# A change to a kernel

A Trainium2 kernel in raw Bass for eight cores. Each change is traced through the code before it is run; then its result is given, and at the end why.

## The inputs

From the reference program:

~~~python
D_MODEL = 1024
BATCH = 1
SEQ = 1024
DEPTH = 1
M_HEADS = 4
M_HEAD_DIM = 128
M_WIDTH = M_HEADS * M_HEAD_DIM
M_CONV = 4
M_CHUNK = 64
A_HEADS = 8
A_NOPE = 64
A_ROPE = 32
A_V = 64
A_QK = A_NOPE + A_ROPE
A_Q_RANK = 256
A_KV_RANK = 128
A_WIDTH = A_HEADS * A_V
ROPE_THETA = 10000.0
Q_BLOCK = 128
D_FF = ((8 * D_MODEL + 3 * 256 - 1) // (3 * 256)) * 256
NORM_EPS = 1e-6
IN_SIZES = (M_WIDTH, M_WIDTH, M_WIDTH, M_WIDTH, M_HEADS, M_HEADS,
            A_Q_RANK, A_KV_RANK, A_ROPE, D_MODEL, D_MODEL)
D_IN = sum(IN_SIZES)
kernel_name = "hybrid_mlstm_mla_gated_block"
_drawn_inputs = setup_inputs
def setup_inputs(seed: int = 0) -> dict:
    key = jax.random.key(seed)
    ks = jax.random.split(key, 24)
    f32 = jnp.float32
    nrm = lambda k, shape, s: jax.random.normal(k, shape, f32) * s
    gain = lambda k, shape: 1.0 + 0.02 * jax.random.normal(k, shape, f32)
    L = DEPTH
    x = jax.random.normal(ks[0], (BATCH, SEQ, D_MODEL), f32)
    c = jax.random.normal(ks[1], (BATCH, D_MODEL), f32)
    offs = jax.random.randint(ks[2], (BATCH, 1), 0, 1024, dtype=jnp.int32)
    positions = (offs + jnp.arange(SEQ, dtype=jnp.int32)[None, :]).astype(jnp.int32)
    return {
        "x": x,
        "c": c,
        "positions": positions,
        "w_ada": nrm(ks[3], (L, D_MODEL, 6 * D_MODEL), 0.5 * D_MODEL ** -0.5),
        "b_ada": nrm(ks[4], (L, 6 * D_MODEL), 0.02),
        "g_mix": gain(ks[5], (L, D_MODEL)),
        "w_in": nrm(ks[6], (L, D_MODEL, D_IN), D_MODEL ** -0.5),
        "conv_w": nrm(ks[7], (L, M_CONV, 2 * M_WIDTH), M_CONV ** -0.5),
        "conv_b": nrm(ks[8], (L, 2 * M_WIDTH), 0.02),
        "b_igate": nrm(ks[9], (L, M_HEADS), 0.1),
        "b_fgate": jnp.linspace(3.0, 6.0, M_HEADS, dtype=f32)[None, :] + nrm(ks[10], (L, M_HEADS), 0.1),
        "g_mhead": gain(ks[11], (L, M_WIDTH)),
        "g_q_lat": gain(ks[12], (L, A_Q_RANK)),
        "w_uq": nrm(ks[13], (L, A_Q_RANK, A_HEADS * A_QK), A_Q_RANK ** -0.5),
        "g_kv_lat": gain(ks[14], (L, A_KV_RANK)),
        "w_ukv": nrm(ks[15], (L, A_KV_RANK, A_HEADS * (A_NOPE + A_V)), A_KV_RANK ** -0.5),
        "w_branch_m": nrm(ks[16], (L, M_WIDTH, D_MODEL), M_WIDTH ** -0.5),
        "w_branch_a": nrm(ks[17], (L, A_WIDTH, D_MODEL), A_WIDTH ** -0.5),
        "w_out": nrm(ks[18], (L, D_MODEL, D_MODEL), D_MODEL ** -0.5),
        "g_ffn": gain(ks[19], (L, D_MODEL)),
        "w_ffn_in": nrm(ks[20], (L, D_MODEL, 2 * D_FF), D_MODEL ** -0.5),
        "w_ffn_out": nrm(ks[21], (L, D_FF, D_MODEL), D_FF ** -0.5),
        "g_final": gain(ks[22], (D_MODEL,)),
    }
def setup_inputs(seed=0):
    import zlib
    import numpy as np
    out = dict(_drawn_inputs(seed))
    spreads = {}
    factors = {'b_ada': 3.092,
     'g_mix': 8.0,
     'conv_b': 193.711,
     'b_igate': 64.0,
     'g_mhead': 30.894,
     'g_q_lat': 8.0,
     'w_uq': 3.002,
     'g_kv_lat': 8.0,
     'g_ffn': 8.0,
     'g_final': 23.348}
    for name, (base, spread) in spreads.items():
        noise = np.random.default_rng([zlib.crc32(name.encode()), seed]).standard_normal(out[name].shape)
        drawn = base * np.exp(spread * noise) if base else spread * noise
        out[name] = __import__('jax').numpy.asarray(drawn.astype(out[name].dtype))
    for name, factor in factors.items():
        out[name] = (out[name] * factor).astype(out[name].dtype)
    return out
~~~

## The kernel

This version passes the check below. Parts that the changes do not touch are left out, as marked.

~~~python
from contextlib import ExitStack
import numpy as np
import concourse.bass as bass
from concourse import mybir
F32, F32R, I32 = mybir.dt.float32, mybir.dt.float32r, mybir.dt.int32
ALU, ACT, AX = mybir.AluOpType, mybir.ActivationFunctionType, mybir.AxisListType
P = 128
BANK = 512
CORES = 8
S = 1024
D = 1024
NC = S // P
OWN = NC - 1
KT = D // P
MH, MD = 4, 128
MW = MH * MD
CONV = 4
VA = MD + 2
AH, NOPE, ROPE, AV = 8, 64, 32, 64
AQK = NOPE + ROPE
QR, KVR = 256, 128
AW = AH * AV
FF = ((8 * D + 3 * 256 - 1) // (3 * 256)) * 256
FT = FF // P
EPS = 1e-6
NEG = -1e30
HALO = P + CONV
C_K, C_V, C_O, C_I, C_F = MW, 2 * MW, 3 * MW, 4 * MW, 4 * MW + MH
C_QL = C_F + MH
C_KVL = C_QL + QR
C_KR = C_KVL + KVR
C_GATE = C_KR + ROPE
LKR, LF, LI, LW = KVR, KVR + ROPE, KVR + ROPE + MH, KVR + ROPE + 2 * MH
PW = 1024
P_KM, P_LV, P_V, P_QM, P_QL, P_OM, P_G, P_BM, P_BA, P_OUT, P_FI = 0, 4, 7, 11, 15, 17, 21, 37, 41, 45, 53
FB = FF // 256
P_FO = P_FI + 4 * FB
NPANEL = P_FO + FT
LVW, LVK, VW = LW + MD, 3, (MH - 1) * MD
RAW, XP, XRAW, SLOTS = 4, 4, 8, 4
NADA = 6 * KT
def run(first, n):
    return tuple(range(first, first + n))
def ada(first, n):
    return run(NPANEL + first, n)
LOAD_X = (*ada(0, 2), P_KM, *ada(2, 2))
LOAD_KEYS = (*ada(4, 2), P_KM + 1, *ada(6, 4), P_KM + 2, *ada(10, 2), P_KM + 3, *ada(12, 4))
XPIECES = KT // 2
PIECES = ((0, 0, 1), (1, 0, 1), (0, 1, 2), (1, 1, 2), *((k, 0, 2) for k in range(2, KT)))
POOL_LOW = tuple(n for n, (k, _, _) in enumerate(PIECES) if k in (3, 5, 7))
POOL_PANELS = run(P_KM + 1, 3)
LOAD_VALUES = (*run(P_LV, 3), *ada(16, 2), P_V, *run(P_QM, 4), *run(P_QL, 2), *ada(18, 4), P_V + 1, P_V + 2, *ada(22, 3), P_V + 3, *ada(25, 3),
               *run(P_OM, 4), *run(P_G, 4))
LOAD_GATES = (*run(P_G + 4, 4), *ada(28, 2), *run(P_G + 8, 4), *ada(30, 2))
LOAD_LAST_GATES = (*run(P_G + 12, 4), *ada(32, 2), *run(P_BM, 2))
LOAD_BRANCH = (*ada(34, 2), P_BM + 2, *ada(36, 2), P_BM + 3, *ada(38, 6), *run(P_BA, 4))
LOAD_TAIL = (*ada(44, 4), *run(P_OUT, NPANEL - P_OUT))
LOADS = ((run(0, RAW + XP), LOAD_X + LOAD_KEYS + LOAD_VALUES + LOAD_GATES), (run(0, RAW), LOAD_LAST_GATES),
         (run(0, RAW) + run(RAW + XP, XRAW), LOAD_BRANCH + LOAD_TAIL))
def places():
    where, last, turns, position = {}, {}, {}, 0
    for slots, loads in LOADS:
        for n in loads:
            slot = min(slots, key=lambda i: last[i][0] if i in last else -1)
            where[n] = (slot, turns.get(slot, 0), last[slot][1] if slot in last else None)
            last[slot] = (position, n)
            turns[slot] = turns.get(slot, 0) + 1
            position += 1
    return where
COLS = {}
# ... lines 71 to 73 left out
NCOLS = sum(n for _, n in COLS.values())
R_MH, R_BG = 0, MW
NROWS = R_BG + 2 * MH
K_ID, K_TMASK, K_TRIS, K_TRII, K_INV = 0, P, 2 * P, 3 * P, 4 * P
K_GMASK = K_INV + ROPE // 2
K_VALID, K_QVALID = K_GMASK + NC, K_GMASK + 2 * NC
NCONST = K_QVALID + HALO
VORDER = (3, 4, 5, 6, 7, 0, 1, 2)
WHERE = places()
SCALE = AQK ** -0.5
HALVES = (slice(0, BANK), slice(BANK, D))
TURN = (6.28125, 1.93500518798828125e-3, 3.0192172958656e-7)
MAGIC = 1.5 * 2.0 ** 23
# ... lines 87 to 104 left out
    def __init__(self, eng, sem, n=0):
        self.eng, self.sem, self.n = eng, sem, n
    def then(self, ins):
        ins.then_inc(self.sem, 1)
        self.n += 1
        return ins
    def wait(self):
        self.eng.wait_ge(self.sem, self.n)
def col(m, name, n=0):
    return m.cols[:, COLS[name][0] + n:COLS[name][0] + n + 1]
def kn(ap, k):
    return ap.rearrange("p (k n) -> p k n", k=k)
def bc(ap, n):
    return ap.unsqueeze(2).broadcast_to([ap.shape[0], ap.shape[1], n])
def width(n):
    return LVK * LVW if P_LV <= n < P_V else 2 * VW if P_V <= n < P_QM else PW
def raw(m, n):
    slot, w = WHERE[n][0], width(n)
    return m.raw[:, slot, 0:w] if slot < RAW else m.xp[:, slot - RAW, 0:w] if slot < RAW + XP else m.xraw[:, slot - RAW - XP, 0:w]
def landed(eng, m, n):
    slot, turn, _ = WHERE[n]
    earlier = 1 if RAW + XP <= slot < RAW + XP + 2 * XPIECES else 0
    eng.wait_ge(m.raw_landed[slot], 16 * (turn + earlier + 1))
def whole(n):
    return P_QM <= n < P_BM
def nth(n):
    return n if n < P_QM else n - (P_BM - P_QM)
def load(sp, m, n):
    slot, _, last = WHERE[n]
    if last is not None:
        if whole(last):
            sp.wait_ge(m.raw_used, last - P_QM + 1)
        elif last >= NPANEL:
            sp.wait_ge(m.ada_done, last - NPANEL + 1)
        else:
            sp.wait_ge(m.w_lo, nth(last) + 1)
    src = m.io.w_ada[n - NPANEL] if n >= NPANEL else m.io.panels[n, :, 0:width(n)]
    sp.dma_start(raw(m, n), src).then_inc(m.raw_landed[slot], 16)
def ada_dot(dve, m, i):
    w = raw(m, NPANEL + i)
    landed(dve, m, NPANEL + i)
    dve.scalar_tensor_tensor(out=w, in0=w, scalar=1.0, in1=m.csil[:, :], op0=ALU.mult, op1=ALU.mult,
                             accum_out=m.ada[:, i:i + 1]).then_inc(m.ada_done, 1)
def split_hi(act, m, n):
    landed(act, m, n)
    if nth(n) >= SLOTS:
        act.wait_ge(m.w_used, nth(n) - SLOTS + 1)
    act.activation(m.whi[:, nth(n) % SLOTS, 0:width(n)], raw(m, n), ACT.Copy).then_inc(m.w_hi, 1)
def split_lo(dve, m, n):
    dve.wait_ge(m.w_hi, nth(n) + 1)
    if nth(n) >= SLOTS:
        dve.wait_ge(m.w_used, nth(n) - SLOTS + 1)
    dve.tensor_tensor(m.wlo[:, nth(n) % SLOTS, 0:width(n)], raw(m, n), m.whi[:, nth(n) % SLOTS, 0:width(n)],
                      ALU.subtract).then_inc(m.w_lo, 1)
def panel(m, n, k):
    return kn(m.whi[:, nth(n) % SLOTS, 0:width(n)], k), kn(m.wlo[:, nth(n) % SLOTS, 0:width(n)], k)
def panel_ready(pe, m, n):
    pe.wait_ge(m.w_lo, nth(n) + 1)
def product(pe, out, lhs, rhs, start, stop):
    pe.matmul(out, lhs[0], rhs[0], start=start, stop=False)
    pe.matmul(out, lhs[0], rhs[1], start=False, stop=False)
    return pe.matmul(out, lhs[1], rhs[0], start=False, stop=stop)
def banks(m, n, w=BANK):
    return m.ps[:, n * BANK:n * BANK + w]
def whole_columns(pe, m, x, bank, n, k0, kn_, n0, start, stop):
    landed(pe, m, n)
    w = kn(raw(m, n), kn_)
    for k in range(kn_):
        mm = pe.matmul(banks(m, bank, n0), x[:, k0 + k, :], w[:, k, :], start=start and k == 0, stop=stop and k == kn_ - 1)
    mm.then_inc(m.raw_used, 1)
def stage_project(nc, m, io):
    with ExitStack() as ctx:
        alloc = lambda name, shape, dt=F32: ctx.enter_context(nc.sbuf_tensor(name, shape, dt))
        sem = lambda name: nc.alloc_semaphore(name)
# ... lines 179 to 189 left out
        sq = alloc("sq", [P, 2, QR])
        squares = temp.rearrange("p s (k n) -> p s k n", k=2)
        rot = m.gos[:, :].rearrange("p (a t n) -> p a t n", a=4, t=NC)
        u_late = m.u_late
# ... lines 194 to 198 left out
        c_landed = sem("c_landed")
        c_sig, c_sil, c_spread, c_ready = sem("c_sig"), sem("c_sil"), sem("c_spread"), sem("c_ready")
        sq_act, sq_dve, sq_used = (sem(n) for n in ("sq_act", "sq_dve", "sq_used"))
        ms_ready, rms_ready, rms_spread, rms_wide = (sem(n) for n in ("ms_ready", "rms_ready", "rms_spread", "rms_wide"))
        ready = sem("pool_ready")
        x_scaled, u_ready, u_wide, ulo_ready, ulo_pool = (sem(n) for n in ("x_scaled", "u_ready", "u_wide", "ulo_ready", "ulo_pool"))
# ... lines 205 to 212 left out
        def tokens(n):
            return slice(PIECES[n][1] * BANK, PIECES[n][2] * BANK)
        def low_ready(eng, n):
            mine = sum(i in POOL_LOW for i in range(n + 1))
            if n in POOL_LOW:
                eng.wait_ge(ulo_pool, mine)
            else:
                eng.wait_ge(ulo_ready, n + 1 - mine)
        def low_all_ready(eng):
            eng.wait_ge(ulo_ready, len(PIECES) - len(POOL_LOW))
            eng.wait_ge(ulo_pool, len(POOL_LOW))
        def on_sync(sp):
            sp.dma_start(csil[0:1, :], io.c).then_inc(c_landed, 16)
            def half_of_x(half):
                for j in range(XPIECES):
                    sp.dma_start(xs[:, 2 * j:2 * j + 2, half * BANK:(half + 1) * BANK], io.xt[half, j]).then_inc(x_landed[half * XPIECES + j], 16)
            half_of_x(0)
            sp.dma_start(m.ident, io.const[:, K_ID:K_ID + P]).then_inc(const_landed, 16)
            sp.dma_start(m.cols[:, :], io.cols).then_inc(cols_landed, 16)
            for n in LOAD_X:
                load(sp, m, n)
            half_of_x(1)
            for n in LOAD_KEYS:
                load(sp, m, n)
                if n == P_KM + 2:
                    sp.dma_start(m.const[:, P:NCONST], io.const[:, P:NCONST]).then_inc(const_landed, 16)
                    sp.dma_start(pos_i[:, :], io.positions).then_inc(pos_landed, 16)
            sp.dma_start(m.rows[:, :], io.rows.partition_broadcast(P)).then_inc(rows_landed, 16)
            for n in LOAD_VALUES:
                load(sp, m, n)
        def on_pool(pool):
            own = Count(pool, m.pool_own)
            pool.memset(m.ones[:, :], 1.0).then_inc(ready, 1)
            pool.memset(m.neghalf[:, :], -0.5).then_inc(ready, 1)
            for s in range(2):
                pool.memset(conv[:, s, 0:CONV], 0.0).then_inc(ready, 1)
            for half in range(2):
                pool.wait_ge(ms_ready, 4 * half + 4)
                pool.tensor_tensor(m.stat[:, NC + 4 * half:NC + 4 * half + 4], m.stat[:, 4 * half:4 * half + 4], m.neghalf[:, 0:4], ALU.pow).then_inc(rms_ready, 1)
            def u_low(n):
                k, c = PIECES[n][0], tokens(n)
                pool.wait_ge(u_wide, sum(i in POOL_LOW for i in range(n + 1)))
                pool.tensor_tensor(ulo[:, k, c], xs[:, k, c], uhi[:, k, c], ALU.subtract).then_inc(ulo_pool, 1)
            for n, i in enumerate(POOL_LOW):
                split_lo(pool, m, POOL_PANELS[n])
                u_low(i)
            pool.wait_ge(u_ready, len(PIECES))
            low_all_ready(pool)
            pool.memset(m.vaug[:, :, :, MD:VA], 1.0).then_inc(ready, 1)
            pool.tensor_tensor(u_late, uhi[:, :, S - HALO:S], ulo[:, :, S - HALO:S], ALU.add).then_inc(late_ready, 1)
            step = lambda ins: (own.then(ins), own.wait())
            inv = m.const[:, K_INV:K_INV + ROPE // 2].unsqueeze(1).broadcast_to([P, NC, ROPE // 2])
            part_of_turns = rot[:, 0:2, :, :].rearrange("p a t n -> p a (t n)")
            pool.wait_ge(pos_ready, 1)
            pool.wait_ge(const_landed, 32)
            for half in range(2):
                step(pool.tensor_tensor(kn(ang[:, half, :], NC), bc(pos[:, :], ROPE // 2), inv, ALU.mult))
# ... lines 270 to 277 left out
            pool.tensor_scalar(ang[:, :, :], ang[:, :, :], 3.1415925, -3.1415925, ALU.min, ALU.max).then_inc(ang_ready, 1)
            s = m.stat[:, 2 * NC:3 * NC]
            pool.wait_ge(lat_sq, NC)
            step(pool.tensor_scalar(s, s, 1.0 / KVR, EPS, ALU.mult, ALU.add))
            pool.tensor_tensor(m.stat[:, 3 * NC:4 * NC], s, m.neghalf[:, 0:NC], ALU.pow).then_inc(lat_rms, 1)
            s = m.stat[:, 4 * NC:4 * NC + 1]
            pool.wait_ge(ql_sq, 1)
            step(pool.tensor_scalar(s, s, 1.0 / QR, EPS, ALU.mult, ALU.add))
            pool.tensor_tensor(m.stat[:, 4 * NC + 1:4 * NC + 2], s, m.neghalf[:, 0:1], ALU.pow).then_inc(ql_rms, 1)
            m.pool_steps = own.n
        def on_act(act):
            own = Count(act, m.act_own)
            act.wait_ge(c_landed, 16)
            act.activation(crow, csil[0:1, :], ACT.Sigmoid).then_inc(c_sig, 1)
            def spread(half):
                act.wait_ge(rms_spread, half + 1)
                act.activation(rms[:, half * BANK:(half + 1) * BANK], banks(m, 1 + 2 * half), ACT.Copy).then_inc(rms_wide, 1)
            def high_part(n):
                k, c = PIECES[n][0], tokens(n)
                act.wait_ge(x_scaled, n + 1)
                act.activation(uhi[:, k, c], xs[:, k, c], ACT.Identity, bias=aff[:, KT + k:KT + k + 1]).then_inc(u_ready, 1)
                if n in POOL_LOW:
                    act.activation(xs[:, k, c], xs[:, k, c], ACT.Identity, bias=aff[:, KT + k:KT + k + 1]).then_inc(u_wide, 1)
            for i in range(2 * XPIECES):
                half, j = divmod(i, XPIECES)
                act.wait_ge(x_landed[i], 16)
                if i >= 2:
                    act.wait_ge(sq_used, i - 1)
                n = 1 if half == 0 else 2
                act.activation(squares[:, i % 2, 0:n, :], xs[:, 2 * j:2 * j + n, half * BANK:(half + 1) * BANK], ACT.Square).then_inc(sq_act, 1)
                if i == 1:
                    act.wait_ge(c_spread, 1)
                    for half, c in enumerate(HALVES):
                        act.activation(csil[:, c], banks(m, 4 + 2 * half), ACT.Copy).then_inc(c_ready, 1)
                if i == XPIECES - 1:
                    split_hi(act, m, P_KM)
                    spread(0)
                    high_part(0)
                    high_part(1)
            spread(1)
            for n in range(2, len(PIECES)):
                high_part(n)
                k = PIECES[n][0]
                if n >= 3 and k in (1, 3, 5):
                    split_hi(act, m, P_KM + (k + 1) // 2)
                if k == 6:
                    act.wait_ge(pos_landed, 16)
                    act.activation(pos[:, :], pos_i[:, :], ACT.Copy).then_inc(pos_ready, 1)
            def keys_in(t):
                act.wait_ge(*((km_done, t + 1) if t < 3 else (m.w_used, P_KM + 4)))
                if t >= 2:
                    act.wait_ge(conv_acc, t - 1)
                else:
                    act.wait_ge(ready, 4)
                    act.wait_ge(sq_used, 2 * XPIECES)
                act.activation(temp[:, t % 2, :], banks(m, 2 * t, S), ACT.Copy).then_inc(km_copied, 1)
            def conv_first(t):
                act.wait_ge(km_drained, t + 1)
                act.activation(m.kt[:, t, :], conv[:, t % 2, 1:1 + S], ACT.Identity, scale=col(m, "conv_w", MH + t), bias=col(m, "conv_b", MH + t)).then_inc(conv_tap, 1)
            def conv_silu(t):
                act.wait_ge(conv_acc, t + 1)
                act.activation(m.kt[:, t, :], m.kt[:, t, :], ACT.Silu).then_inc(m.kt_ready, 1)
            def latent(t):
                if t == 0:
                    act.wait_ge(ready, 5)
                act.wait_ge(*((lat_done, t + 1) if t < 7 else (m.w_used, P_V)))
                act.activation(m.lat[:, t, :], banks(m, t, LW), ACT.Copy).then_inc(lat_drained, 1)
                act.activation(m.vaug[:, t, 0, 0:MD], banks(m, t)[:, LW:LVW], ACT.Copy).then_inc(v0_drained, 1)
            def values(i):
                t = VORDER[i]
                act.wait_ge(*((v_done, i + 1) if i < 7 else (m.w_used, P_V + 4)))
                act.activation(m.vaug[:, t, 1:MH, 0:MD], kn(banks(m, t, VW), MH - 1), ACT.Copy).then_inc(m.v_drained, 1)
            def high(first, n):
                for p in range(first, first + n):
                    split_hi(act, m, p)
            high(P_LV, 3)
            keys_in(0)
# ... lines 355 to 370 left out
            for t in range(NC):
                if t >= 2:
                    act.wait_ge(lat_sq, t - 1)
                act.activation(sq[:, t % 2, 0:KVR], m.lat[:, t, 0:KVR], ACT.Square, accum_out=m.stat[:, 2 * NC + t:2 * NC + t + 1]).then_inc(lat_sq, 1)
            conv_silu(3)
            act.wait_ge(late_ready, 1)
# ... lines 377 to 380 left out
            act.wait_ge(lat_sq, NC)
            act.activation(sq[:, 0, :], m.qlat[:, :], ACT.Square, accum_out=m.stat[:, 4 * NC:4 * NC + 1]).then_inc(ql_sq, 1)
            act.wait_ge(g_ready, 1)
            own.then(act.activation(gt[:, :, :], gx[:, :, :], ACT.Abs))
# ... lines 385 to 390 left out
            for t in range(NC):
                act.activation(m.ckv[:, t, :], m.ckv[:, t, :], ACT.Copy, scale=m.stat[:, 3 * NC + t:3 * NC + t + 1]).then_inc(m.ckv_ready, 1)
            act.wait_ge(ang_ready, 1)
            act.activation(m.cs[:, :, :], ang[:, :, :], ACT.Sin).then_inc(sin_ready, 1)
            high(P_V + 2, 1)
            act.wait_ge(ql_rms, 1)
            act.activation(m.qlat[:, :], m.qlat[:, :], ACT.Copy, scale=m.stat[:, 4 * NC + 1:4 * NC + 2]).then_inc(m.qlat_ready, 1)
            high(P_V + 3, 1)
            act.wait_ge(conv_acc, 5)
# ... lines 400 to 402 left out
        def on_dve(dve):
            own = Count(dve, m.dve_own, m.dve_steps)
            def step(ins):
                own.then(ins)
                own.wait()
            dve.wait_ge(c_sig, 1)
            dve.tensor_tensor(crow, crow, csil[0:1, :], ALU.mult).then_inc(c_sil, 1)
            def dots(first, n):
                for i in range(first, first + n):
                    ada_dot(dve, m, i)
            def affine(k):
                dve.wait_ge(m.ada_done, 2 * k + 2)
                dve.tensor_tensor(aff[:, KT + k:KT + k + 1], m.ada[:, 2 * k:2 * k + 1], col(m, "b_sh1", k), ALU.add).then_inc(aff_ready, 1)
                dve.scalar_tensor_tensor(out=aff[:, k:k + 1], in0=m.ada[:, 2 * k + 1:2 * k + 2], scalar=col(m, "b_sc1", k), in1=col(m, "g_mix", k),
                                         op0=ALU.add, op1=ALU.mult).then_inc(aff_ready, 1)
            def scaled(n):
                k, c = PIECES[n][0], tokens(n)
                dve.wait_ge(rms_wide, PIECES[n][2])
                dve.wait_ge(aff_ready, 2 * k + 2)
                for j in range(PIECES[n][1], PIECES[n][2]):
                    dve.wait_ge(x_landed[j * XPIECES + k // 2], 16)
                dve.scalar_tensor_tensor(out=xs[:, k, c], in0=xs[:, k, c], scalar=aff[:, k:k + 1], in1=rms[:, c], op0=ALU.mult, op1=ALU.mult).then_inc(x_scaled, 1)
            def u_low(n):
                k, c = PIECES[n][0], tokens(n)
                dve.wait_ge(u_ready, n + 1)
                dve.scalar_tensor_tensor(out=ulo[:, k, c], in0=xs[:, k, c], scalar=aff[:, KT + k:KT + k + 1], in1=uhi[:, k, c],
                                         op0=ALU.add, op1=ALU.subtract).then_inc(ulo_ready, 1)
            def low(first, n):
                for p in range(first, first + n):
                    split_lo(dve, m, p)
            def mean_square(half):
                dve.wait_ge(sq_used, XPIECES * (half + 1))
                for t in range(4):
                    dve.tensor_scalar(m.stat[:, 4 * half + t:4 * half + t + 1], banks(m, 2 * t + 1)[:, half:half + 1], 1.0 / D, EPS, ALU.mult, ALU.add).then_inc(ms_ready, 1)
            for j in range(XPIECES):
                dve.wait_ge(x_landed[j], 16)
                if j >= 2:
                    dve.wait_ge(sq_used, j - 1)
                x = xs[:, 2 * j + 1, 0:BANK]
                dve.tensor_tensor(squares[:, j % 2, 1, :], x, x, ALU.mult).then_inc(sq_dve, 1)
            dve.wait_ge(cols_landed, 16)
            c = COLS["b_sc1"][0]
            dve.tensor_scalar(m.cols[:, c:c + 2 * KT], m.cols[:, c:c + 2 * KT], 1.0, None, ALU.add).then_inc(b_ready, 1)
            dve.wait_ge(c_ready, 2)
            dve.wait_ge(b_ready, 1)
            mean_square(0)
            dots(0, 2)
            affine(0)
            scaled(0)
            low(P_KM, 1)
            u_low(0)
            dots(2, 2)
            affine(1)
            scaled(1)
            u_low(1)
            mean_square(1)
            scaled(2)
            scaled(3)
            u_low(2)
            for n in range(4, len(PIECES)):
                k = PIECES[n][0]
                dots(2 * k, 2)
                affine(k)
                scaled(n)
                if n - 1 not in POOL_LOW:
                    u_low(n - 1)
            if len(PIECES) - 1 not in POOL_LOW:
                u_low(len(PIECES) - 1)
            def keys_in(t):
                dve.wait_ge(km_copied, t + 1)
                dve.wait_ge(const_landed, 32)
                last = kn(temp[:, t % 2, :], NC)[:, :, P - CONV + 1:P]
                dve.tensor_tensor(last, last, bc(m.const[:, K_VALID:K_VALID + NC], CONV - 1), ALU.mult).then_inc(km_drained, 1)
            def taps(t, out, src, width, first):
                for j in range(1, CONV):
                    w = col(m, "conv_w", j * 2 * MH + t)
                    ins = dve.scalar_tensor_tensor(out=out, in0=src[:, first + j:first + j + width], scalar=w, in1=out, op0=ALU.mult, op1=ALU.add)
                    if j < CONV - 1:
                        step(ins)
                return ins
            def keys_conv(t):
                dve.wait_ge(conv_tap, t + 1)
                dve.wait_ge(km_drained, t + 1)
                taps(MH + t, m.kt[:, t, :], conv[:, t % 2, :], S, 1).then_inc(conv_acc, 1)
            dve.wait_ge(ready, 4)
            dve.wait_ge(m.w_lo, P_LV)
            low(P_LV, 3)
            dots(16, 2)
            keys_in(0)
            keys_in(1)
# ... lines 493 to 498 left out
            keys_conv(3)
            dots(18, 2)
            dve.wait_ge(lat_drained, NC)
            dve.wait_ge(rows_landed, 16)
# ... lines 503 to 526 left out
            dve.sem_inc(m.lf_ready, 1)
            dots(20, 2)
            low(P_V + 1, 1)
            dve.wait_ge(sin_ready, 1)
# ... lines 531 to 537 left out
            dve.tensor_tensor(m.kr[:, :, ROPE // 2:ROPE], rot[:, 2, :, :], rot[:, 3, :, :], ALU.add).then_inc(m.kr_ready, 1)
            dots(22, 2)
            low(P_V + 2, 1)
            dots(24, 1)
            low(P_V + 3, 1)
            dots(25, 3)
            m.dve_steps = own.n
        def on_pe(pe):
            pe.wait_ge(ready, 4)
            pe.wait_ge(c_sil, 1)
            for half, c in enumerate(HALVES):
                mm = pe.matmul(banks(m, 4 + 2 * half), m.ones[0:1, :], crow[:, c], start=True, stop=True)
            mm.then_inc(c_spread, 1)
            def sum_squares(i):
                half, j = divmod(i, XPIECES)
                if i == 0:
                    pe.wait_ge(ready, 1)
                pe.wait_ge(sq_act, i + 1)
                if half == 0:
                    pe.wait_ge(sq_dve, j + 1)
                for k in range(2):
                    for t in range(4):
                        mm = pe.matmul(banks(m, 2 * t + 1)[:, half:half + 1], squares[:, i % 2, k, t * P:(t + 1) * P], m.ones[:, 0:1],
                                       start=j + k == 0, stop=j == XPIECES - 1 and k == 1)
                mm.then_inc(sq_used, 1)
            def spread(half):
                pe.wait_ge(const_landed, 16)
                pe.wait_ge(rms_ready, half + 1)
                for t in range(4):
                    mm = pe.matmul(banks(m, 1 + 2 * half)[:, t * P:(t + 1) * P], m.stat[:, NC + 4 * half + t:NC + 4 * half + t + 1].broadcast_to([P, P]), m.ident,
                                   start=True, stop=True)
                mm.then_inc(rms_spread, 1)
            u = lambda k, c0, w: (uhi[:, k, c0:c0 + w], ulo[:, k, c0:c0 + w])
            def keys(t, half, k):
                w = [x[:, k % 2, t * P:(t + 1) * P] for x in panel(m, P_KM + k // 2, 2)]
                return product(pe, banks(m, 2 * t + half), w, u(k, half * BANK, BANK), k == 0, k == KT - 1)
            for i in range(XPIECES):
                sum_squares(i)
            spread(0)
            for n, (k, first, last) in enumerate(PIECES):
                if n == 0:
                    panel_ready(pe, m, P_KM)
                    pe.wait_ge(c_ready, 2)
                elif k % 2 == 0 and k:
                    panel_ready(pe, m, P_KM + k // 2)
                if n == 1:
                    sum_squares(XPIECES)
                elif n == 2:
                    for i in range(XPIECES + 1, 2 * XPIECES):
                        sum_squares(i)
                    spread(1)
                    pe.wait_ge(rms_wide, 2)
                low_ready(pe, n)
                for t in range(4):
                    for half in range(first, last):
                        mm = keys(t, half, k)
                    if k == KT - 1 and t < 3:
                        mm.then_inc(km_done, 1)
                if k % 2 and last == 2:
                    mm.then_inc(m.w_used, 1)
            for g in range(2):
                for j in range(3):
                    if g == 0:
                        panel_ready(pe, m, P_LV + j)
                    w = panel(m, P_LV + j, LVK)
                    ks = range(LVK * j, min(LVK * (j + 1), KT))
                    for t in range(4 * g, 4 * g + 4):
                        if j == 0 and t % 2 == 0:
                            pe.wait_ge(km_drained, t // 2 + 1)
                        for k in ks:
                            mm = product(pe, banks(m, t, LVW), u(k, t * P, P), [x[:, k % LVK, :] for x in w], k == 0, k == KT - 1)
                        if j == 2 and t < NC - 1:
                            mm.then_inc(lat_done, 1)
                    if g:
                        mm.then_inc(m.w_used, 1)
            pe.wait_ge(late_ready, 1)
            for first in range(2):
                for j in range(4):
                    landed(pe, m, P_QM + j)
                    w = kn(raw(m, P_QM + j), 2)
                    for t in (first, first + 2):
                        if j == 0 and first == 0:
                            pe.wait_ge(v0_drained, t // 2 + 1)
                        for k in range(2):
                            mm = pe.matmul(banks(m, t // 2)[:, t % 2 * HALO:(t % 2 + 1) * HALO], w[:, k, t * P:(t + 1) * P], u_late[:, 2 * j + k, :],
                                           start=j + k == 0, stop=j == 3 and k == 1)
                    if first:
                        mm.then_inc(m.raw_used, 1)
# ... lines 626 to 640 left out
def stage_mix(nc, m, io):
    with ExitStack() as ctx:
        alloc = lambda name, shape, dt=F32: ctx.enter_context(nc.sbuf_tensor(name, shape, dt))
        sem = lambda name: nc.alloc_semaphore(name)
# ... lines 645 to 647 left out
        KH, KL, QL, ONE = 0, 2 * ROPE, ROPE, 3 * ROPE
# ... lines 649 to 679 left out
        def on_sync(sp):
            sp.wait_ge(m.w_used, P_QM)
            sp.dma_start(wuq[:, :, :], io.w_uq.rearrange("(k p) n -> p k n", p=P)).then_inc(w_landed, 16)
            sp.dma_start(wukt[:, :, :], io.w_ukt).then_inc(w_landed, 16)
            sp.dma_start(wuv[:, :, :], io.w_uv).then_inc(w_landed, 16)
            sp.dma_start(kmask, io.kmask).then_inc(w_landed, 16)
            for n in LOAD_GATES + LOAD_LAST_GATES:
                load(sp, m, n)
            sp.wait_ge(num_done, 1)
            for n in LOAD_BRANCH:
                load(sp, m, n)
        def on_pool(pool):
            pool.wait_ge(m.z_drained, 2)
            pool.wait_ge(m.rows_landed, 16)
            pool.tensor_tensor(m.gos[:, :], m.gos[:, :], m.rows[:, R_MH:R_MH + MW], ALU.mult).then_inc(gos_ready, 1)
            for t in range(NC):
                pool.wait_ge(st_ready, t + 1)
                pool.wait_ge(d_ready, t + 1)
                pool.tensor_tensor(st[:, t, :], st[:, t, :], dd[:, t % 4, :], ALU.mult).then_inc(sw_ready, 1)
            pool.wait_ge(var_ready, 1)
            pool.tensor_tensor(var[:, :], var[:, :], m.neghalf[:, 0:MH], ALU.pow).then_inc(rms_ready, 1)
        def on_act(act):
# ... lines 702 to 705 left out
            act.activation(eye[:, :], m.ident, ACT.Copy)
            act.activation(qr[ONE:ONE + 1, :, :], m.ones[ONE:ONE + 1, :].unsqueeze(1).broadcast_to([1, AH, P]), ACT.Copy).then_inc(mask_ready, 1)
            for half in range(2):
                act.wait_ge(ckvt_done, half + 1)
# ... lines 710 to 713 left out
            def scores_t(t):
                act.wait_ge(st_done, t + 1)
                act.activation(st[:, t, :], banks(m, 3), ACT.Copy, scale=MD ** -0.5).then_inc(st_ready, 1)
            def gate(i):
                act.wait_ge(m.raw_used, P_G + 4 * i + 4 - P_QM)
                act.activation(m.gsig[:, i * BANK:(i + 1) * BANK], banks(m, 1), ACT.Copy).then_inc(g_drained, 1)
            def decays(t):
                act.wait_ge(*((rb_ready, 1) if t < OWN else (rbm_ready, 1)))
                src = rb if t < OWN else rbm
                if t >= 4:
                    act.wait_ge(sw_ready, t - 3)
                for h in range(MH):
                    ins = act.activation(dd[:, t % 4, h * P:(h + 1) * P], src[:, h * P:(h + 1) * P], ACT.Exp, bias=a_[:, t, h:h + 1])
                ins.then_inc(d_ready, 1)
# ... lines 728 to 762 left out
            def turned(h):
                act.wait_ge(t_done, 2 * h + 1)
                if h >= 4:
                    act.wait_ge(pv_done, h // 2 - 1)
                act.activation(pt[:, 0:4, (h % 4) * P:(h % 4 + 1) * P], kn(banks(m, 4), 4), ACT.Copy).then_inc(t_act, 1)
            def latent_out(g):
                act.wait_ge(pv_done, g + 1)
                act.activation(olat[:, g, :], banks(m, 6, 2 * P), ACT.Copy, scale=col(m, "g_kv")).then_inc(olat_ready, 1)
# ... lines 771 to 793 left out
        def on_dve(dve):
            own = Count(dve, m.dve_own, m.dve_steps)
            def step(ins):
                own.then(ins)
                own.wait()
            def dots(first, n):
                for i in range(first, first + n):
                    ada_dot(dve, m, i)
# ... lines 802 to 848 left out
            def maxima(h):
                dve.wait_ge(sc_done, h + 1)
                step(dve.tensor_reduce(mx[:, h:h + 1], banks(m, 2 * (h % 2), S), AX.X, ALU.max))
                dve.tensor_scalar(nb[:, h:h + 1], mx[:, h:h + 1], -SCALE, None, ALU.mult).then_inc(nb_ready, 1)
            def turned(h):
                dve.wait_ge(t_done, 2 * h + 2)
                if h >= 4:
                    dve.wait_ge(pv_done, h // 2 - 1)
                dve.tensor_copy(pt[:, 4:8, (h % 4) * P:(h % 4 + 1) * P], kn(banks(m, 5), 4)).then_inc(t_dve, 1)
# ... lines 858 to 862 left out
            for h in range(AH):
# ... lines 864 to 878 left out
                if h == 5:
                    dve.wait_ge(ss_ready, MH)
                    step(dve.tensor_tensor(var[:, :], ss[:, :], den[:, :], ALU.mult))
                    dve.tensor_scalar(var[:, :], var[:, :], 1.0 / MD, EPS, ALU.mult, ALU.add).then_inc(var_ready, 1)
                    dve.wait_ge(rms_ready, 1)
                    dve.wait_ge(gos_ready, 1)
# ... lines 885 to 916 left out
            def gates(i, js):
                if js[0] == 0:
                    pe.wait_ge(*((g_drained, i) if i else (m.v_drained, 7)))
                    pe.wait_ge(m.own_ready, 1)
                for j in js:
                    whole_columns(pe, m, m.uown, 1, P_G + 4 * i + j, 2 * j, 2, BANK, j == 0, j == 3)
            def scores_t(t):
                if t == 0:
                    pe.wait_ge(m.z_drained, 2)
                    pe.wait_ge(m.qt_ready, 1)
                    pe.wait_ge(m.kt_ready, MH)
                else:
                    pe.wait_ge(st_ready, t)
                for h in range(MH):
                    mm = pe.matmul(banks(m, 3)[:, h * P:(h + 1) * P], m.kt[:, h, t * P:(t + 1) * P], m.qt[:, h, :], start=True, stop=True)
                mm.then_inc(st_done, 1)
# ... lines 933 to 1001 left out
            def turn(h):
                pe.wait_ge(e_ready, h + 1)
                if h == 0:
                    pe.wait_ge(num_ready, 2)
                for half in range(2):
                    if h:
                        pe.wait_ge(*((t_act, h) if half == 0 else (t_dve, h)))
                    for t in range(4 * half, 4 * half + 4):
                        mm = pe.transpose(banks(m, 4 + half)[:, (t % 4) * P:(t % 4 + 1) * P], prob[:, h % 2, t * P:(t + 1) * P], m.ident)
                    mm.then_inc(t_done, 1)
            def latent_out(g):
                pe.wait_ge(t_act, 2 * g + 2)
                pe.wait_ge(t_dve, 2 * g + 2)
                pe.wait_ge(*((olat_ready, g) if g else (qabs_split, 2)))
                for t in range(NC):
                    mm = pe.matmul(banks(m, 6, 2 * P), m.ckv[:, t, :], pt[:, t, (g % 2) * 2 * P:(g % 2 + 1) * 2 * P], start=t == 0, stop=t == NC - 1)
                mm.then_inc(pv_done, 1)
            def heads_out(g):
                pe.wait_ge(olat_ready, g + 1)
                for i in range(2):
                    h = 2 * g + i
                    mm = pe.matmul(banks(m, 7)[:, h * AV:(h + 1) * AV], olat[:, g, i * P:(i + 1) * P], wuv[:, h, :], start=True, stop=True)
                if g == AH // 2 - 1:
                    mm.then_inc(o_done, 1)
            def numerators():
                pe.wait_ge(sw_ready, NC)
                pe.wait_ge(m.v_drained, NC)
                for h in range(MH):
                    for t in range(NC):
                        mm = pe.matmul(banks(m, 4 + h // 2)[:, (h % 2) * 256:(h % 2) * 256 + VA], st[:, t, h * P:(h + 1) * P], m.vaug[:, t, h, :], start=t == 0, stop=t == NC - 1)
                mm.then_inc(num_done, 1)
# ... lines 1033 to 1046 left out
def stage_tail(nc, m, io):
    with ExitStack() as ctx:
        alloc = lambda name, shape, dt=F32: ctx.enter_context(nc.sbuf_tensor(name, shape, dt))
        sem = lambda name: nc.alloc_semaphore(name)
# ... lines 1051 to 1059 left out
        squares, var = alloc("squares", [P, D]), alloc("tail_var", [P, 2, 4])
# ... lines 1061 to 1070 left out
        def _(sp):
            for n in LOAD_TAIL:
                load(sp, m, n)
                if n == P_OUT + 4:
                    sp.dma_start(xown[:, :], io.x_own).then_inc(x_landed, 16)
                if n == P_FI + 4:
                    sp.dma_start(final[:, :], io.g_final.partition_broadcast(P)).then_inc(tail_landed, 16)
            for half, c in enumerate(HALVES):
                sp.wait_ge(out_ready, half + 1)
                sp.dma_start(io.out[:, c], hn[:, c]).then_inc(out_stored, 16)
            sp.wait_ge(out_stored, 32)
        @block.gpsimd
        def _(pool):
            for i in range(2):
                pool.wait_ge(var_ready, i + 1)
                pool.tensor_tensor(var[:, i, 3:4], var[:, i, 2:3], m.neghalf[:, 0:1], ALU.pow).then_inc(rms_ready, 1)
        @block.scalar
        def _(act):
# ... lines 1089 to 1091 left out
            def gate(i, g):
                act.wait_ge(gt_done, i + 1)
                act.activation(g[:, :], banks(m, 6, D), ACT.Copy).then_inc(gt_ready, 1)
# ... lines 1095 to 1103 left out
            for n in range(P_OUT + 4, P_FI + 4):
                split_hi(act, m, n)
                if n == P_OUT + 5:
                    gate(1, gt2)
            def sum_squares(i):
                for half, c in enumerate(HALVES):
                    act.wait_ge(h_ready, 2 * i + half + 1)
                    act.activation(squares[:, c], h[:, c], ACT.Square, accum_out=var[:, i, half:half + 1]).then_inc(sq_done, 1)
            sum_squares(0)
            for k in range(KT):
                act.wait_ge(u_ready, k + 1)
                act.activation(uhi[:, k, :], u2[:, k, :], ACT.Copy).then_inc(u_hi, 1)
            def hidden_hi(i):
                act.wait_ge(hid_turned, i + 1)
                act.activation(hhi[:, 2 * i:2 * i + 2, :], kn(banks(m, i % 2, 256), 2), ACT.Copy).then_inc(hid_hi, 1)
# ... lines 1119 to 1132 left out
        def _(dve):
            own = Count(dve, m.dve_own, m.dve_steps)
            def step(ins):
                own.then(ins)
                own.wait()
# ... lines 1138 to 1167 left out
            def residual(i, g, base):
                dve.wait_ge(gt_ready, i + 1)
                for half, c in enumerate(HALVES):
                    dve.wait_ge(*((m.w_used, nth((P_FI, NPANEL)[i])) if half else (half_done, i + 1)))
                    step(dve.tensor_tensor(ya[:, c], banks(m, 2, D)[:, c], g[:, c], ALU.mult))
                    dve.tensor_tensor(h[:, c], ya[:, c], base[:, c], ALU.add).then_inc(h_ready, 1)
                if i == 0:
                    split_lo(dve, m, P_FI + 1)
                dve.wait_ge(sq_done, 2 * i + 2)
                step(dve.tensor_tensor(var[:, i, 2:3], var[:, i, 0:1], var[:, i, 1:2], ALU.add))
                dve.tensor_scalar(var[:, i, 2:3], var[:, i, 2:3], 1.0 / D, EPS, ALU.mult, ALU.add).then_inc(var_ready, 1)
                dve.wait_ge(rms_ready, i + 1)
            dve.wait_ge(x_landed, 16)
            residual(0, gt1, xown[:, :])
            for c in HALVES:
                dve.tensor_scalar(hn[:, c], h[:, c], var[:, 0, 3:4], None, ALU.mult).then_inc(hn_ready, 1)
            def u_low(k):
                dve.wait_ge(u_hi, k + 1)
                dve.tensor_tensor(ulo[:, k, :], u2[:, k, :], uhi[:, k, :], ALU.subtract).then_inc(u_lo, 1)
# ... lines 1187 to 1196 left out
            def hidden_lo(i):
                dve.wait_ge(hid_hi, i + 1)
                dve.tensor_tensor(hlo[:, 2 * i:2 * i + 2, :], kn(banks(m, i % 2, 256), 2), hhi[:, 2 * i:2 * i + 2, :], ALU.subtract).then_inc(hid_lo, 1)
# ... lines 1200 to 1222 left out
            def gate(i):
                for k in range(KT):
                    mm = pe.matmul(banks(m, 6, D)[:, k * P:(k + 1) * P], m.gcol[:, i * KT + k:i * KT + k + 1].broadcast_to([P, P]), m.ident, start=True, stop=True)
                mm.then_inc(gt_done, 1)
            def half_panel(n, half, bank, x, k, start, stop):
                panel_ready(pe, m, n)
                return product(pe, banks(m, bank + half), [y[:, k, :] for y in x], [y[:, 0, half * BANK:(half + 1) * BANK] for y in panel(m, n, 1)], start, stop)
            def rows_panel(n, bank, x, k, start, stop):
                for half in range(2):
                    mm = half_panel(n, half, bank, x, k, start, stop)
                mm.then_inc(m.w_used, 1)
            def last_panels(first, x, blocks):
                for half in range(2):
                    for n in (blocks - 2, blocks - 1):
                        mm = half_panel(first + n, half, 2, x, n, False, n == blocks - 1)
                        if half:
                            mm.then_inc(m.w_used, 1)
                    if half == 0:
                        mm.then_inc(half_done, 1)
# ... lines 1242 to 1270 left out
            def turn_hidden(i):
                pe.wait_ge(hid_ready, i + 1)
                if i >= 2:
                    pe.wait_ge(hid_lo, i - 1)
                for k in range(2):
                    mm = pe.transpose(banks(m, i % 2)[:, k * P:(k + 1) * P], hid[:, i % 2, k * P:(k + 1) * P], m.ident)
                mm.then_inc(hid_turned, 1)
# ... lines 1278 to 1303 left out
def overlay(nc, *tensors):
    with ExitStack() as over:
        return [over.enter_context(nc.sbuf_tensor(*t)) for t in tensors]
def program(nc, io):
    with ExitStack() as ctx:
        m = Record()
        m.io = io
        alloc = lambda name, shape, dt=F32: ctx.enter_context(nc.sbuf_tensor(name, shape, dt))
        sem = lambda name: nc.alloc_semaphore(name)
# ... lines 1313 to 1315 left out
        m.w_hi, m.w_lo, m.w_used, m.raw_used, m.ada_done = (sem(n) for n in ("w_hi", "w_lo", "w_used", "raw_used", "ada_done"))
        m.const, m.cols, m.ones = alloc("const", [P, NCONST]), alloc("cols", [P, NCOLS]), alloc("ones", [P, P])
        m.ident = m.const[:, K_ID:K_ID + P]
        m.stat, m.neghalf = alloc("stat", [P, 5 * NC]), alloc("neghalf", [P, NC])
# ... lines 1320 to 1331 left out
        m.ps = ctx.enter_context(nc.psum_tensor("ps", [P, 8 * BANK], F32))
        with ExitStack() as mid:
            tmp = lambda name, shape, dt=F32: mid.enter_context(nc.sbuf_tensor(name, shape, dt))
# ... lines 1335 to 1348 left out
            m.xraw = ctx.enter_context(nc.sbuf_tensor("xraw", [P, XRAW, PW], F32, side="right"))
# ... lines 1350 to 1352 left out
            def _(sp):
                project[0](sp)
                mix[0](sp)
            @block.gpsimd
            def _(pool):
                project[1](pool)
                mix[1](pool)
            @block.scalar
            def _(act):
                project[2](act)
                mix[2](act)
            @block.vector
            def _(dve):
                project[3](dve)
                mix[3](dve)
            @block.tensor
            def _(pe):
                project[4](pe)
                mix[4](pe)
        stage_tail(nc, m, io)
def weight_panels(w_in, w_branch_m, w_branch_a, w_out, w_ffn_in, w_ffn_out):
    def blocks(w, k, n):
        return list(w.reshape(-1, k, P, n).transpose(0, 2, 1, 3).reshape(-1, P, k * n))
# ... lines 1376 to 1388 left out
def ada_pieces(w):
    first = [np.stack([w[:, n * D:(n + 1) * D] for n in (a, a + 1)], axis=1).reshape(D, 2, KT, P).transpose(2, 1, 3, 0) for a in (0, 3)]
    rest = [w[:, a * D:(a + 1) * D].T.reshape(KT, P, D) for a in (2, 5)]
    return np.concatenate([x.reshape(-1, P, D) for x in first + rest])
def build(nc, args, out):
    io = Record()
    io.panels, io.w_ada, io.c, io.cols, io.rows, io.g_final = (args[n] for n in ("panels", "w_ada", "c", "cols", "rows", "g_final"))
    io.w_uq, io.w_ukt, io.w_uv = (args[n] for n in ("w_uq", "w_ukt", "w_uv"))
    io.xt, io.x_own, io.positions, io.const, io.kmask = (args[n] for n in ("xt", "x_own", "positions", "const", "kmask"))
    io.out = out
    program(nc, io)
def kernel(**inputs):
# ... lines 1401 to 1423 left out
    args = {name: nc.dram_tensor(f"in_{name}", v.shape, mybir.dt.from_np(v.dtype), kind="ExternalInput").ap() for name, v in maps[0].items()}
    out = nc.dram_tensor("out_rows", (P, D), F32, kind="ExternalOutput").ap()
# ... lines 1426 to 1429 left out
~~~

## The check

Each version is built for the chip and then run in the instruction-level simulator with its race detector on. The run must end, and the outputs must be finite and agree with the reference within bounds. A version can fail by a data race, a semaphore race, a deadlock, NaN or inf, wrong values, a read of memory that it has not written, or a refusal by the build. The simulator fills memory that was never written with NaN and refuses most reads of bytes that still belong to an earlier tile.

## Change 1, to the kernel above

~~~diff
--- before.py
+++ after.py
@@ -46,7 +46,7 @@
 LOAD_X = (*ada(0, 2), P_KM, *ada(2, 2))
 LOAD_KEYS = (*ada(4, 2), P_KM + 1, *ada(6, 4), P_KM + 2, *ada(10, 2), P_KM + 3, *ada(12, 4))
 XPIECES = KT // 2
-PIECES = ((0, 0, 1), (1, 0, 1), (0, 1, 2), (1, 1, 2), *((k, 0, 2) for k in range(2, KT)))
+PIECES = tuple((k, 0, 2) for k in range(KT))
 POOL_LOW = tuple(n for n, (k, _, _) in enumerate(PIECES) if k in (3, 5, 7))
 POOL_PANELS = run(P_KM + 1, 3)
 LOAD_VALUES = (*run(P_LV, 3), *ada(16, 2), P_V, *run(P_QM, 4), *run(P_QL, 2), *ada(18, 4), P_V + 1, P_V + 2, *ada(22, 3), P_V + 3, *ada(25, 3),
@@ -229,9 +229,9 @@
             half_of_x(0)
             sp.dma_start(m.ident, io.const[:, K_ID:K_ID + P]).then_inc(const_landed, 16)
             sp.dma_start(m.cols[:, :], io.cols).then_inc(cols_landed, 16)
+            half_of_x(1)
             for n in LOAD_X:
                 load(sp, m, n)
-            half_of_x(1)
             for n in LOAD_KEYS:
                 load(sp, m, n)
                 if n == P_KM + 2:
@@ -309,17 +309,15 @@
                     act.wait_ge(c_spread, 1)
                     for half, c in enumerate(HALVES):
                         act.activation(csil[:, c], banks(m, 4 + 2 * half), ACT.Copy).then_inc(c_ready, 1)
-                if i == XPIECES - 1:
-                    split_hi(act, m, P_KM)
+                if i == XPIECES + 1:
                     spread(0)
-                    high_part(0)
-                    high_part(1)
+            split_hi(act, m, P_KM)
             spread(1)
-            for n in range(2, len(PIECES)):
+            for n in range(len(PIECES)):
                 high_part(n)
                 k = PIECES[n][0]
-                if n >= 3 and k in (1, 3, 5):
-                    split_hi(act, m, P_KM + (k + 1) // 2)
+                if k in (0, 2, 4):
+                    split_hi(act, m, P_KM + 1 + k // 2)
                 if k == 6:
                     act.wait_ge(pos_landed, 16)
                     act.activation(pos[:, :], pos_i[:, :], ACT.Copy).then_inc(pos_ready, 1)
@@ -433,7 +431,7 @@
             def mean_square(half):
                 dve.wait_ge(sq_used, XPIECES * (half + 1))
                 for t in range(4):
-                    dve.tensor_scalar(m.stat[:, 4 * half + t:4 * half + t + 1], banks(m, 2 * t + 1)[:, half:half + 1], 1.0 / D, EPS, ALU.mult, ALU.add).then_inc(ms_ready, 1)
+                    dve.tensor_scalar(m.stat[:, 4 * half + t:4 * half + t + 1], banks(m, 2 * t + 1 - half)[:, 0:1], 1.0 / D, EPS, ALU.mult, ALU.add).then_inc(ms_ready, 1)
             for j in range(XPIECES):
                 dve.wait_ge(x_landed[j], 16)
                 if j >= 2:
@@ -446,23 +444,14 @@
             dve.wait_ge(c_ready, 2)
             dve.wait_ge(b_ready, 1)
             mean_square(0)
+            mean_square(1)
             dots(0, 2)
             affine(0)
             scaled(0)
             low(P_KM, 1)
-            u_low(0)
-            dots(2, 2)
-            affine(1)
-            scaled(1)
-            u_low(1)
-            mean_square(1)
-            scaled(2)
-            scaled(3)
-            u_low(2)
-            for n in range(4, len(PIECES)):
-                k = PIECES[n][0]
-                dots(2 * k, 2)
-                affine(k)
+            for n in range(1, len(PIECES)):
+                dots(2 * n, 2)
+                affine(n)
                 scaled(n)
                 if n - 1 not in POOL_LOW:
                     u_low(n - 1)
@@ -557,7 +546,7 @@
                     pe.wait_ge(sq_dve, j + 1)
                 for k in range(2):
                     for t in range(4):
-                        mm = pe.matmul(banks(m, 2 * t + 1)[:, half:half + 1], squares[:, i % 2, k, t * P:(t + 1) * P], m.ones[:, 0:1],
+                        mm = pe.matmul(banks(m, 2 * t + 1 - half)[:, 0:1], squares[:, i % 2, k, t * P:(t + 1) * P], m.ones[:, 0:1],
                                        start=j + k == 0, stop=j == XPIECES - 1 and k == 1)
                 mm.then_inc(sq_used, 1)
             def spread(half):
@@ -571,22 +560,19 @@
             def keys(t, half, k):
                 w = [x[:, k % 2, t * P:(t + 1) * P] for x in panel(m, P_KM + k // 2, 2)]
                 return product(pe, banks(m, 2 * t + half), w, u(k, half * BANK, BANK), k == 0, k == KT - 1)
-            for i in range(XPIECES):
+            for i in range(2 * XPIECES):
+                if i == XPIECES:
+                    pe.wait_ge(c_ready, 2)
                 sum_squares(i)
-            spread(0)
+                if i == XPIECES:
+                    spread(0)
+            spread(1)
             for n, (k, first, last) in enumerate(PIECES):
                 if n == 0:
-                    panel_ready(pe, m, P_KM)
                     pe.wait_ge(c_ready, 2)
-                elif k % 2 == 0 and k:
+                    pe.wait_ge(rms_wide, 2)
+                if k % 2 == 0:
                     panel_ready(pe, m, P_KM + k // 2)
-                if n == 1:
-                    sum_squares(XPIECES)
-                elif n == 2:
-                    for i in range(XPIECES + 1, 2 * XPIECES):
-                        sum_squares(i)
-                    spread(1)
-                    pe.wait_ge(rms_wide, 2)
                 low_ready(pe, n)
                 for t in range(4):
                     for half in range(first, last):
~~~

### Trace

1. The diff in order.
- `PIECES` goes from ten entries to eight, all `(k, 0, 2)`. `POOL_LOW` becomes positions (3, 5, 7).
- SP: `half_of_x(1)` moves ahead of `LOAD_X`.
- ACT: `spread(0)` moves to i == 5. `split_hi(P_KM)` moves after the squares loop. The `high_part` loop runs 0..7, with `split_hi` of `P_KM+1`, `+2`, `+3` after k = 0, 2, 4.
- DVE and PE: the half-1 sums move to banks 0, 2, 4, 6, column 0.
- DVE: both `mean_square` calls come first, then a regular loop. `low(P_KM)` stays right after `scaled(0)`.
- PE: eight `sum_squares` calls, with `c_ready` awaited at i == 4, `spread(0)` after i == 4 and `spread(1)` after the loop. The panel waits are rewritten.

2. SP order. The waits in `load` come only from slot reuse. The first eight positions (ada0, ada1, P_KM, ada2, ada3, ada4, ada5, P_KM+1) take slots 0..7 with `last` None. No wait stood between the old and new places of `half_of_x(1)`, so the move changes only timing.

3. Do the new sum banks collide? Half 1 writes bank 2t+1-1 = 0, 2, 4, 6. The broadcast of c sits in banks 4 and 6 and is read by ACT, which then gives `c_ready` 2. PE runs `pe.wait_ge(c_ready, 2)` at i == 4, before the first half-1 matmul. DVE reads banks 1, 3, 5, 7 in `mean_square(0)` while PE writes the even banks. `spread(0)` writes bank 1 only after `rms_ready` 1, which follows `ms_ready` 4. `spread(1)` writes bank 3 after `rms_ready` 2, hence after DVE has read the even banks. Keys start after `rms_wide` 2, so ACT has left banks 1 and 3. Each bank holds one group, with start at j + k == 0. The banks are kept apart.

4. Deadlock around `spread(0)`? ACT i = 4 needs `sq_used` 3 and gives `sq_act` 5. i = 5 needs `sq_used` 4 and gives `sq_act` 6. Then ACT waits `rms_spread` 1. PE needs only `sq_act` 5 for sum 4, then `rms_ready` 1, from Pool after `ms_ready` 4, from DVE after `sq_used` 4 and `c_ready` 2 (given at ACT i = 1). ACT i = 6 needs `sq_used` 5 and i = 7 needs 6; PE gives both. DVE `mean_square(1)` needs `sq_used` 8. This chain has no cycle.

5. The squares buffer: ACT i = 4 writes `squares[:, 0, 0:2]`, including the part DVE wrote at j = 2. Its wait `sq_used` 3 means PE sum 2, which itself waited `sq_dve` 3, has finished. For `const_landed`, the second DMA follows load `P_KM+2`. Behind it lies ada8's wait `w_lo` 1, meant for `low(P_KM)`, which follows `rms_wide` 2 and so both PE waits of 16. That argument rests on `w_lo` 1 meaning `P_KM`, which step 7 tests.

6. Loads and low parts. `P_KM+2` (position 12) needs `ada_done` 4, given by `dots(2, 2)` at n = 1; ACT wants the panel after `high_part(2)`. `P_KM+3` (position 15) reuses slot 7 and needs `w_lo` 2; ACT wants it after `high_part(4)`, when Pool can already have done `P_KM+1`. ada10 and ada11 precede it, so DVE n = 5 is fed. DVE does low parts 0, 1, 2, 4, 6 and Pool 3, 5, 7. PE at n = 2 waits `ulo_ready` 3, at n = 3 `ulo_pool` 1, at n = 7 `ulo_pool` 3. `w_used` is given at k = 1, 3, 5, 7, four times, as before. The counts agree and nothing blocks.

7. Who increments `w_lo`, and in what order? DVE gives the first through `low(P_KM)`; Pool is meant to give the second through `split_lo(pool, m, P_KM+1)`. Pool's line waits only `w_hi` 2, since nth = 1 < SLOTS. Its earlier wait, `ms_ready` 8, is met before DVE reaches `dots(0, 2)`.
`w_hi` 2 comes from ACT's `split_hi(P_KM + 1)`. In the old code that ran at n = 3 after `high_part(3)`, waiting `x_scaled` 4. DVE issued `scaled(3)` after `low(P_KM)` and also after `u_low(1)`, so Pool's increment followed DVE's.
Now it runs at k = 0, after `high_part(0)`, waiting `x_scaled` 1. DVE's sequence is `scaled(0)`, `low(P_KM)`. The increment of `x_scaled` to 1 precedes `low(P_KM)`.

8. Does another line order the two? `high_part(0)` waits only `x_scaled`. `split_hi(P_KM+1)` waits its landing in slot 7, a load without a wait, and no `w_used`. Pool waits neither `w_lo` nor `ulo_ready` before `split_lo`. The path scaled(0) → ACT → Pool runs beside `low(P_KM)`, whose own wait is `w_hi` 1. Engines run independently, so nothing makes DVE's increment first.

9. Which waits can be met wrongly? PE `panel_ready(P_KM)` waits `w_lo` 1, and SP before ada8 (slot 2, last = P_KM) also waits `w_lo` 1. Either increment can meet them. SP's previous waits, `ada_done` 1 and 2, come from `dots(0, 2)`, ahead of `low(P_KM)`, and do not close it. If Pool were first, ada8 would overwrite `raw(P_KM)` while DVE still reads it. PE is also held by `ulo_ready` 1, which DVE gives after `low(P_KM)`, so its data is safe; its wait remains ambiguous.
In ordinary timing DVE goes first: it has one operation to do, against two or three on ACT and one on Pool. The values would then be right, and what remains is the unordered pair of increments on one semaphore.

10. Do later `w_lo` increments have the same fault? DVE's `low(P_LV, 3)` is preceded by `dve.wait_ge(m.w_lo, P_LV)`, which is 4, so that hand-over is ordered. Pool's `P_KM+2` and `P_KM+3` are on one queue. `P_KM+2` comes after `u_wide` 1, hence after `high_part(3)` and `scaled(3)`, behind `low(P_KM)`. Only the first pair is loose.

11. Weighing. Banks, counts, accumulation groups and deadlock chains close on the printed lines. The `w_lo` hand-over from DVE to Pool lost its order when `split_hi(P_KM+1)` moved from behind `x_scaled` 4 to behind `x_scaled` 1. The data race on slot 2 needs an unlikely schedule, while the ambiguity of `w_lo` 1 exists in every run. The race detector is expected to report a semaphore race on `w_lo`.

Verdict before the run: it fails with a semaphore race (chance of passing: 8 in 100).

### Result

The version failed with a semaphore race.

~~~text
SemaphoreRace: Pool (I-244) increments semaphore 117:w_lo from 1 to 2 and is not ordered after SP (I-75)'s wait for it >= 1, which can be met by DVE (I-732) (incremented it to 1) and also by this update: on hardware the wait may pass after either.
~~~

## Trying a fix

Step 7 found it: `split_hi(P_KM + 1)` moved behind `x_scaled` 1, so Pool's I-244, taking `w_lo` from 1 to 2, is unordered after DVE's I-732. SP's I-75 waits for 1. Pool must wait for DVE's count, ahead of its first `split_lo`; ACT's new order can stay.

~~~diff
--- before.py
+++ after.py
@@ -254,4 +254,5 @@
                 pool.wait_ge(u_wide, sum(i in POOL_LOW for i in range(n + 1)))
                 pool.tensor_tensor(ulo[:, k, c], xs[:, k, c], uhi[:, k, c], ALU.subtract).then_inc(ulo_pool, 1)
+            pool.wait_ge(m.w_lo, P_KM + 1)
             for n, i in enumerate(POOL_LOW):
                 split_lo(pool, m, POOL_PANELS[n])
~~~

Pool's first increment now follows the increment that both SP and PE count in `w_lo` 1. Pool's next two share its queue, and DVE already waits for 4 before adding more. The new wait closes no cycle: `low(P_KM)` needs only `w_hi` 1 and the norms, for which Pool has already given both `rms_ready`. The remaining risk is a second race hidden by the first, in the moved sums or loads; the printed waits appear to cover those. Chance of passing: 90 in 100.

The patched version passed the check.

The run confirms that one wait removes the reported race and that no second fault stops the simulator; the patched version was not run on a chip. The patch cures the fault and gives up only the overlap of Pool's first `split_lo` with `low(P_KM, 1)`. The forecast's "needs only `w_hi` 1 and the norms" is false: DVE's queue first also needs ada0 and ada1 landed, `cols_landed` and `c_ready` 2. No cycle follows.

## Why change 1 failed

For a wait for at least a count, another engine's increment is safe when ordered after the wait, or after the increments that the wait counted. The message applies this to SP's wait; the Trainium skill's architecture page says that engines synchronize only through semaphores. Before the change, `scaled(3)`, behind `low(P_KM, 1)` in DVE's queue, kept Pool back. On a chip, ada8's DMA could overwrite `raw(P_KM)` under DVE's read; that schedule was not run.

The trace in hindsight. The verdict before the run was right, by the real cause. Steps 7 to 9 decided it, and they hold.

Step 5 says of the second const DMA's order "That argument rests on `w_lo` 1 meaning `P_KM`". The order does not depend on it: the load of `P_KM+2` reuses slot 4 and waits `ada_done` 4, given by `dots(2, 2)` after `scaled(0)`, which waits `rms_wide` 2. That alone orders the DMA.

Step 4 is false in "PE needs only `sq_act` 5 for sum 4, then `rms_ready` 1": `c_ready` 2 and `const_landed` 16 are awaited too, and no cycle follows.

The patched version, with only a wait added, settles the doubts on banks, counts and deadlock for the simulator.

To carry over. When a change moves the step that enables one engine's increment of a semaphore shared by two engines, look at every wait for the lower count, slot-reuse loads included. For each, check that the increment it does not count is still ordered after that wait, or after the increments that it counts.
